# A change to a kernel

A Trainium2 kernel in raw Bass. Each change is traced through the code before it is run; then its result is given, and at the end why.

## The inputs

From the reference program:

~~~python
D_MODEL = 2048
BATCH = 1
SEQ = 256
DEPTH = 2
CHUNK = 64
N_MIXERS = 2
N_A = (DEPTH + 1) // 2
N_B = DEPTH // 2
RMS_EPS = 1e-6
A_HEAD = 64
A_HEADS = D_MODEL // A_HEAD
A_DECAY_LORA = max(32, int(round(1.8 * D_MODEL ** 0.5 / 32)) * 32)
A_AAA_LORA = max(32, int(round(1.8 * D_MODEL ** 0.5 / 32)) * 32)
A_MV_LORA = max(32, int(round(1.3 * D_MODEL ** 0.5 / 32)) * 32)
A_GATE_LORA = max(32, int(round(0.6 * D_MODEL ** 0.8 / 32)) * 32)
A_GN_EPS = A_HEAD * 1e-5
B_HEADS = 16
B_HEAD_DIM = 128
B_KV_RANK = 512
B_IDX_HEADS = 8
B_IDX_DIM = 128
TOPK_MAX = 256
Q_BLOCK = 128
B_Q_W = B_HEADS * B_HEAD_DIM
B_QI_W = B_IDX_HEADS * B_IDX_DIM
B_IN_W = B_Q_W + B_KV_RANK + B_QI_W + B_IDX_DIM + B_IDX_HEADS
B_SCALE = B_HEAD_DIM ** -0.5
B_IDX_W_SCALE = (B_IDX_HEADS ** -0.5) * (B_IDX_DIM ** -0.5)
D_FF = ((8 * D_MODEL // 3 + 255) // 256) * 256
kernel_name = 'hybrid_rwkv7_dsa_adaln_encoder'
~~~

The reference program's inputs, by name, type and shape:

~~~text
x: float32 [1, 256, 2048]
c: float32 [1, 2048]
ada_w: float32 [2, 2048, 12288]
ada_b: float32 [2, 12288]
a_mu: float32 [1, 6, 2048]
a_w_rkv: float32 [1, 3, 2048, 2048]
a_w0: float32 [1, 2048]
a_w1: float32 [1, 2048, 96]
a_w2: float32 [1, 96, 2048]
a_a0: float32 [1, 2048]
a_a1: float32 [1, 2048, 96]
a_a2: float32 [1, 96, 2048]
a_v0: float32 [0, 2048]
a_v1: float32 [0, 2048, 64]
a_v2: float32 [0, 64, 2048]
a_g1: float32 [1, 2048, 256]
a_g2: float32 [1, 256, 2048]
a_k_k: float32 [1, 2048]
a_k_a: float32 [1, 2048]
a_r_k: float32 [1, 32, 64]
a_ln_w: float32 [1, 2048]
a_ln_b: float32 [1, 2048]
a_w_o: float32 [1, 2048, 2048]
b_w_in: float32 [1, 2048, 3720]
b_kv_norm: float32 [1, 512]
b_kidx_norm: float32 [1, 128]
b_w_uk: float32 [1, 16, 128, 512]
b_w_uv: float32 [1, 16, 512, 128]
b_w_o: float32 [1, 2048, 2048]
f_w1: float32 [2, 2048, 5632]
f_w3: float32 [2, 2048, 5632]
f_w2: float32 [2, 5632, 2048]
final_norm: float32 [2048]
~~~

## The kernel

This version passes the check below. Parts that the changes do not touch are left out, as marked.

~~~python
from contextlib import ExitStack
import concourse.bass as bass
from concourse import mybir
P = 128
T = 256
D = 2048
KT = D // P
FF = 5632
FT = FF // P
HD = 64
C = 64
NC = T // C
COLS = 256
UK = 4
UNIT = UK * COLS
RAW, SPL = 8, 4
# ... lines 17 to 33 left out
MUL, ADD, SUB, MAX = ALU.mult, ALU.add, ALU.subtract, ALU.max
# ... lines 35 to 41 left out
ARMED = frozenset(LINEAR_ARMED + HEADS_ARMED)
def one(name):
    return 1 if name in ARMED else 0
# ... lines 45 to 51 stand in the diff
        self.small = prog.small
    def dve_start(self, dve):
        pass
    def dve_end(self, dve):
        pass
    def act(self, act, i, g, used):
        self.small_out(act, i, g, used)
    def small_out(self, act, i, g, used):
        p = self.p
        act.wait_ge(p.s("unit_used"), i * 8 + used)
        act.wait_ge(p.s(f"group_taken{g}"), i + (self.c0 + 1))
        p.nc.scalar.activation(self.small[:, g], p.ps[:, 2 * g:2 * g + 2, T:2 * T], ACT.Copy).then_inc(p.s(f"small_out{g}"), 1)
    def halves_added(self, dve, i, g, out):
        p = self.p
        dve.wait_ge(p.s(f"small_out{g}"), i + (self.c0 + 1))
        p.nc.vector.tensor_tensor(out, p.ps[:, 2 * g:2 * g + 2, 0:T], self.small[:, g], ADD).then_inc(p.s(f"group_taken{g}"), 1)
class Normed:
    def __init__(self, prog, shift, scale):
        self.p, self.shift, self.scale = prog, shift, scale
        self.n0, self.t0, self.a0 = prog.norms, prog.normed, KT * prog.acts
        self.x0 = prog.gateds
        prog.norms += 1
        prog.normed += KT
        prog.acts += 1
# ... lines 76 to 80 left out
        for piece in (self.shift, self.scale):
# ... lines 82 to 84 left out
    def first(self, dve, k):
# ... lines 86 to 88 left out
        at = 16 * self.scale + k
# ... lines 90 to 94 left out
        at = 16 * self.shift + k
# ... lines 96 to 99 left out
        at = 16 * self.shift + k
        p.nc.vector.scalar_tensor_tensor(p.act_lo[:, k, :], p.nt[:, k % 4, :], p.mod[:, at:at + 1],
                                         p.act_hi[:, k, :].bitcast(F32), ADD, SUB).then_inc(p.s("act_ready"), 1)
class Mixed:
    def __init__(self, prog, mu, dst):
        self.p, self.mu, self.hi, self.lo = prog, mu, dst[:, :, 0, :], dst[:, :, 1, :]
        self.m0, self.a0 = prog.mixes, KT * prog.acts
        prog.mixes += KT
        prog.acts += 1
# ... lines 109 to 129 left out
    def first(self, dve, k):
# ... lines 131 to 143 left out
    def pe_wait(self, pe, tiles):
        pe.wait_ge(self.p.s("act_ready"), self.a0 + tiles)
    def beside_act(self, act, i, g):
        for b in range(2):
            self.m1(act, i * 4 + (2 * g + b), b)
        for b in range(2):
            self.copy(act, i * 4 + (2 * g + b), 2 * g + b)
    def beside_dve(self, dve, i, g):
        for b in range(2):
            k = i * 4 + (2 * g + b)
            dve.wait_ge(self.p.s("act_ready"), k + (self.a0 - 3))
            self.mix(dve, k, b, self.p.mixf[:, 2 * g + b:2 * g + b + 1, :])
        for b in range(2):
            self.low(dve, i * 4 + (2 * g + b), 2 * g + b)
class MixedWhole:
    def __init__(self, prog, inputs):
        self.p, self.inputs, self.m0 = prog, inputs, prog.mixes
        prog.mixes += KT * len(inputs)
# ... lines 162 to 177 left out
    def beside_act(self, act, i, g):
        for mu, tiles, k, step, c in self.steps(i, g):
            self.act_one(act, mu, k, step, c)
    def beside_dve(self, dve, i, g):
        for mu, tiles, k, step, c in self.steps(i, g):
            self.dve_one(dve, mu, tiles, k, step, c)
class ToScratch(Evac):
    has_pool = True
    def __init__(self, prog, quantity, n):
        super().__init__(prog)
        self.q, self.n = quantity, n
    def dve(self, dve, i, g, used):
        p = self.p
        if not (isinstance(i, int) and i + self.c0 == 0):
            dve.wait_ge(p.s(f"stored{g}"), i * 16 + 16 * self.c0)
        self.halves_added(dve, i, g, p.stg[g][:])
    def pool(self, pool):
        p = self.p
        with pool.Fori(0, self.n) as i:
            for g in range(2):
                pool.wait_ge(p.s(f"group_taken{g}"), i + (self.c0 + 2))
                pool.dma_start(p.scr[self.q, bass.ds(i * 4 + 2 * g, 2)].rearrange("m p t -> p m t"),
                               p.stg[g][:]).then_inc(p.s(f"stored{g}"), 16)
class AddGated(Evac):
# ... lines 202 to 216 stand in the diff
        if not self.squares:
# ... lines 218 to 225 stand in the diff
        self.halves_added(dve, i, g, p.gsum[:, g])
        dve.wait_ge(p.s(f"group_taken{g}"), i + (self.c0 + 2))
        for b in range(2):
            m = i * 4 + (2 * g + b)
            last = p.nc.vector.scalar_tensor_tensor(p.x[:, bass.ds(m, 1), :], p.gsum[:, g, b:b + 1, :],
                                                    p.mod[:, bass.ds(m + 16 * self.gate, 1)], p.x[:, bass.ds(m, 1), :], MUL, ADD)
# ... lines 232 to 240 stand in the diff
        self.c = prog.glus
        prog.glus += n
    def act(self, act, i, g, used):
        p, nc, s = self.p, self.p.nc, self.p.s
        self.small_out(act, i, g, used)
        if g == 0:
            act.wait_ge(s("group_taken0"), i + (self.c0 + 2))
            act.wait_ge(s("hidden"), i + (self.c + 1))
            nc.scalar.activation(p.sig[:], p.sgt[:], ACT.Sigmoid).then_inc(s("sigmoid"), 1)
        else:
            act.wait_ge(s("hidden"), i + (self.c + 2))
            nc.scalar.activation(p.hid_hi[:, bass.ds(i * 2, 2), :], p.hf[:], ACT.Copy).then_inc(s("hid_hi"), 1)
    def dve(self, dve, i, g, used):
# ... lines 254 to 257 left out
        else:
            dve.wait_ge(s("sigmoid"), i + (self.c + 1))
            nc.vector.tensor_tensor(p.sgt[:], p.sgt[:], p.sig[:], MUL).then_inc(s("silu"), 1)
            dve.wait_ge(s("hid_lo"), i + (self.c + 1))
            self.halves_added(dve, i, 1, p.hf[:])
            dve.wait_ge(s("silu"), i + (self.c + 1))
            dve.wait_ge(s("group_taken1"), i + (self.c0 + 2))
            nc.vector.tensor_tensor(p.hf[:], p.sgt[:], p.hf[:], MUL).then_inc(s("hidden"), 1)
            dve.wait_ge(s("hidden"), i + (self.c + 2))
            dve.wait_ge(s("hid_hi"), i + (self.c + 1))
            nc.vector.tensor_tensor(p.hid_lo[:, bass.ds(i * 2, 2), :], p.hf[:], p.hid_hi[:, bass.ds(i * 2, 2), :].bitcast(F32),
                                    SUB).then_inc(s("hid_lo"), 1)
    def pe_wait(self, pe, tiles):
        pe.wait_ge(self.p.s("hid_lo"), self.c + 1 + (tiles + 1) // 2)
class ToProj(Evac):
    def __init__(self, prog):
        super().__init__(prog)
        self.small = prog.small_beside_proj
    def dve(self, dve, i, g, used):
        p = self.p
        self.halves_added(dve, i, g, p.proj[:, bass.ds(i * 4 + 2 * g, 2), :])
    def dve_end(self, dve):
        p = self.p
        for g in range(2):
            dve.wait_ge(p.s(f"group_taken{g}"), p.cgs_of_proj)
# ... lines 283 to 293 stand in the diff
        self.s0, self.p0, self.c0 = p.split_units, p.pairs, p.cgs
        p.split_units += 8 * n
        p.pairs += n
        p.cgs += n
        self.split_before, p.split_ahead = p.split_ahead, bool(following and "size" in following)
        self.ahead = following["size"] if p.split_ahead else None
        self.stretches, self.sums, at = [], {}, 0
        if p.rows_done is not None:
            self.sums[0], p.rows_done = p.take_piece(p.rows_done), None
        for lo, hi, a in ada:
# ... lines 304 to 315 left out
    def over(self, eng, lo, hi, body):
        if hi - lo == 1:
            body(lo)
# ... lines 319 to 324 stand in the diff
            p.load_unit(sp, u, self.phase["source"](0, u))
        def raw_pair(i, source, a, r):
            for u in range(RAW):
                if source is not None:
                    sp.wait_ge(s("unit_split"), i * 8 + (self.s0 + u + 1))
# ... lines 330 to 332 left out
        for lo, hi, a in self.stretches:
            self.over(sp, lo, min(hi, n - 1), lambda i: raw_pair(i, lambda i, u: self.phase["source"](i + 1, u), a, i - lo))
        lo, hi, a = self.stretches[-1]
        raw_pair(n - 1, (lambda i, u: self.following["source"](0, u)) if self.following else None, a, n - 1 - lo)
    def scalar(self, act):
        p, s0, p0, size, n = self.p, self.s0, self.p0, self.size, self.n
        prepare, evac = self.prepare, self.evac
        for u in range(4):
# ... lines 341 to 348 stand in the diff
                for k in range(4 * u, 4 * u + 2):
                    prepare.high(act, k)
        if prepare:
# ... lines 352 to 357 stand in the diff
                p.split_hi(act, i, u, s0, p0, size)
            if piece is not None:
                p.ada_row_out(act, *piece)
# ... lines 361 to 363 left out
        def body(i, piece=None):
            half(i, piece)
            for u in range(4):
                p.split_hi(act, i + 1, u, s0, p0, size)
# ... lines 368 to 378 stand in the diff
        self.over(act, at, n - 1, body)
        half(n - 1, self.sums.get(n - 1))
# ... lines 381 to 387 stand in the diff
        p, s0, size, n = self.p, self.s0, self.size, self.n
# ... lines 389 to 396 stand in the diff
                else:
                    for k in range(4 * u - 2, 4 * u):
                        prepare.low(dve, k)
                for k in range(4 * u, 4 * u + 4):
                    prepare.first(dve, k)
                    if k >= 4 * u + 2:
                        prepare.low(dve, k - 2)
        if prepare:
# ... lines 405 to 410 stand in the diff
                for u in range(4, 7):
                    p.split_lo(dve, i, u, s0, size)
                if piece is not None:
# ... lines 414 to 424 left out
                for u in range(4):
                    if a is not None and u == 3:
                        p.ada_add(dve, a, i - lo, 1)
                    if not tail:
# ... lines 429 to 439 stand in the diff
            if hi == n and first < n:
                body(n - 1, True)
        evac.dve_end(dve)
    def tensor(self, pe):
        p, s, n, kt = self.p, self.p.s, self.n, self.kt
# ... lines 445 to 451 stand in the diff
                    u = 4 * g + q
                    if u == 5 and piece is not None:
                        p.ada_turn(pe, *piece)
# ... lines 455 to 478 stand in the diff
    has_pool = True
    inner = ((0, (0, 1), 8, 96, (4,), 1), (2, (2, 3, 4, 5), 4, 256, (6, 7), 2), (1, (6, 7), 8, 96, (5,), 3))
    groups = [(q, n + t) for n in range(0, 8, 2) for q in range(2) for t in range(2)] + [(2, n) for n in range(8)]
    first = 4
    def __init__(self, prog, following):
        self.p, self.following = prog, following
        self.p0, self.n0, self.units, self.c0 = prog.pairs, prog.natives, prog.split_units, prog.cgs
        self.m0 = prog.mixes - 2 * KT
        prog.pairs += 2
        prog.natives += 16
        self.mixed = MixedWhole(prog, [(4, prog.lmix[1])])
        I = prog.i
        self.w2, self.a2, self.g2 = I["a_w2"][0], I["a_a2"][0], I["a_g2"][0].rearrange("(k p) n -> p k n", p=P)
        self.taken_first, self.groups_taken = len(self.groups) - 8, 3 + len(self.groups)
# ... lines 493 to 503 left out
    def sync(self, sp):
        p, s = self.p, self.p.s
        for u in range(RAW):
            sp.wait_ge(s("native_used"), self.n0 + u + 1)
# ... lines 508 to 530 left out
        p, nc, s, ps = self.p, self.p.nc, self.p.s, self.p.ps
# ... lines 532 to 561 left out
        p, nc, s, ps = self.p, self.p.nc, self.p.s, self.p.ps
# ... lines 563 to 580 left out
    def tensor(self, pe):
        p, nc, s, ps = self.p, self.p.nc, self.p.s, self.p.ps
        for n, units, kt, cols, banks, done in self.inner:
            for u in units:
                pe.wait_ge(s(f"unit_loaded{u}"), 16 * (self.p0 + 1))
                w = p.raw[:, u, 0:kt * cols].rearrange("p (k n) -> p k n", k=kt)
                k0 = (u - units[0]) * kt
# ... lines 588 to 603 left out
class Prologue:
    has_pool = True
    slots = 6
    rows_bank, sums_bank = (7, 5, 7, 5), 4
    units = [(q, piece, kk) for q in range(4) for kk in range(4) for piece in range(2)]
    last = 2
# ... lines 610 to 613 left out
    def __init__(self, prog, mixed, first):
# ... lines 615 to 617 left out
        I = prog.i
# ... lines 619 to 646 left out
    def pe_wait(self, pe, tiles):
        self.mixed.pe_wait(pe, tiles)
    def sync(self, sp):
        p, s, I = self.p, self.p.s, self.p.i
# ... lines 651 to 655 left out
        for n, (q, piece, kk) in enumerate(self.units):
# ... lines 657 to 721 left out
    def scalar(self, act):
        p, nc, s, ps = self.p, self.p.nc, self.p.s, self.p.ps
        act.wait_ge(s("c_loaded"), 16)
        nc.scalar.activation(p.tmp[:, 0, 0:KT], p.sc[:], ACT.Sigmoid).then_inc(s("first_scalar"), 1)
# ... lines 726 to 733 left out
        for k in range(KT):
            if k >= 2:
                self.after_square(act, k - 2)
            nc.scalar.activation(p.tmp[:, k % 2, :], p.x[:, k, :], ACT.Square).then_inc(s("first_scalar"), 1)
        p.rstd_from_sums(act, 0)
        for q in range(3):
# ... lines 740 to 746 stand in the diff
            nc.scalar.activation(p.hpad[:, k, 1:T + 1], p.hpad[:, k, 1:T + 1], ACT.Identity, scale=p.mod[:, 16 + k:17 + k],
                                 bias=p.mod[:, k:k + 1]).then_inc(s("first_scalar"), 1)
# ... lines 749 to 757 left out
    def vector(self, dve):
        p, nc, s, ps = self.p, self.p.nc, self.p.s, self.p.ps
        self.after_scalar(dve, "sigmoid", 1)
        nc.vector.tensor_tensor(p.sc[:], p.sc[:], p.tmp[:, 0, 0:KT], MUL).then_inc(s("first_vector"), 1)
        self.after_turn(dve, 0)
        for n, (t, r, at) in enumerate(self.tables):
# ... lines 764 to 771 left out
        for piece in range(1, 12, 3):
            at = slice(PV_ADA + 16 * piece, PV_ADA + 16 * piece + 16)
            nc.vector.tensor_scalar(p.pv[:, at], p.pv[:, at], 1.0, None, ADD).then_inc(s("first_vector"), 1)
# ... lines 775 to 792 left out
        q, piece, kk = self.units[n]
# ... lines 794 to 808 left out
        for piece in range(2):
# ... lines 810 to 827 left out
        q, piece, kk = self.units[n]
# ... lines 829 to 838 left out
    def row_out(self, act, q):
        p = self.p
        self.after_part(act, 8 * q + 7)
        if q:
            act.wait_ge(p.s("ada_summed"), q)
        p.nc.scalar.activation(p.stg[1][0:1].rearrange("p a t -> p (a t)"), p.ps[0:1, self.rows_bank[q], :], ACT.Copy).then_inc(p.s("row_out"), 1)
    def sums(self, pe, q):
# ... lines 846 to 857 left out
    def squares(self, pe, ks):
# ... lines 859 to 863 left out
    def tensor(self, pe):
        p, nc, s, ps = self.p, self.p.nc, self.p.s, self.p.ps
        pe.wait_ge(s("made"), self.ident_made)
        pe.wait_ge(s("rows_loaded"), 16 * len(self.rows))
        for n, (t, r, at) in enumerate(self.tables):
# ... lines 869 to 882 left out
        for n in range(1, len(self.units) - self.last, 2):
            self.part(pe, n)
            if n % 8 == 1 and n > 1:
                self.sums(pe, n // 8 - 1)
            if n in (1, 3):
                self.squares(pe, range(8) if n == 1 else range(8, KT))
# ... lines 889 to 901 stand in the diff
class IndexKey:
    has_pool = True
    def __init__(self, prog, following):
        self.p, self.following = prog, following
        self.s0, self.p0 = prog.split_units, prog.pairs
        prog.split_units += 8
        prog.pairs += 1
        self.n = 2 * 136
        self.rows, prog.rows_done = prog.take_piece(prog.rows_done), None
    def sync(self, sp):
        p = self.p
        sp.wait_ge(p.s("cleared"), 1)
        for u in range(RAW):
            sp.wait_ge(p.s("unit_split"), self.s0 + u + 1)
            p.load_unit(sp, u, self.following["source"](0, u))
    def scalar(self, act):
        p = self.p
        act.wait_ge(p.s("cleared"), 1)
        for u in range(RAW):
            p.split_hi(act, 0, u, self.s0, self.p0, self.n)
        act.wait_ge(p.s("unit_used"), self.s0 + 8)
        p.nc.scalar.activation(p.small_beside_proj[:, 0], p.ps[:, 4:6, T:2 * T], ACT.Copy).then_inc(p.s("key_small"), 1)
        p.ada_row_out(act, *self.rows)
    def vector(self, dve):
        p = self.p
        dve.wait_ge(p.s("cleared"), 1)
# ... lines 928 to 941 left out
        pool.sem_inc(self.p.s("cleared"), 1)
class Attention:
    has_pool = False
# ... lines 945 to 947 left out
    def __init__(self, prog):
        self.p = prog
        self.n = HEADS // 2
        self.units = prog.split_units
        self.rows = 160
        prog.rows_done = 10
# ... lines 954 to 957 left out
    def pe_wait(self, pe, tiles):
        pe.wait_ge(self.p.s("o_lo"), tiles + 1)
# ... lines 960 to 970 left out
    def scalar(self, act):
        p, nc, s, ps, A = self.p, self.p.nc, self.p.s, self.p.ps, self.p.A
        nc.scalar.preload_act_table_set("natural_log_exp_and_others")
        for c in (4, 0, 1, 2, 3):
# ... lines 975 to 981 left out
            src = p.proj[:, 16 + c, :] if c < 4 else p.kiw[:, 0, :]
# ... lines 983 to 988 left out
        for kt in range(2):
# ... lines 990 to 1012 left out
        def body(i, more):
# ... lines 1014 to 1042 left out
    def vector(self, dve):
        p, nc, s, ps, A = self.p, self.p.nc, self.p.s, self.p.ps, self.p.A
# ... lines 1045 to 1069 left out
        for n in range(TOPK // 8):
            for qt in range(2):
                src = (p.wrk if n else p.sco)[:, qt, 0:width[qt]]
# ... lines 1073 to 1075 left out
            for qt in range(2):
                src = (p.wrk if n else p.sco)[:, qt, 0:width[qt]]
# ... lines 1078 to 1111 left out
    def tensor(self, pe):
        p, nc, s, ps, A = self.p, self.p.nc, self.p.s, self.p.ps, self.p.A
# ... lines 1114 to 1122 left out
        for kt in range(2):
# ... lines 1124 to 1156 left out
        def body(i, more):
# ... lines 1158 to 1192 left out
class Final:
    has_pool = False
    def __init__(self, prog):
        self.p, self.n0, self.x0 = prog, prog.norms, prog.gateds
# ... lines 1197 to 1237 left out
class Stage:
    has_pool = False
    def __init__(self, sync, scalar, vector, tensor):
        self.sync, self.scalar, self.vector, self.tensor = sync, scalar, vector, tensor
class Program:
    def __init__(self, nc, ctx, ins, out):
# ... lines 1244 to 1247 left out
        self.pairs = 0
        self.cgs = 0
        self.natives = 0
# ... lines 1251 to 1258 stand in the diff
        self.spills = 0
        self.acts = 0
        self.ada_zeros = 0
# ... lines 1262 to 1267 left out
    def s(self, name):
        if name not in self.sems:
            self.sems[name] = self.nc.alloc_semaphore(name)
        return self.sems[name]
# ... lines 1272 to 1275 left out
    def arm(self, eng, names):
        for name in names:
            eng.sem_inc(self.s(name), 1)
    def layout(self):
        nc = self.nc
        at = [16512]
        def place(name, shape, dt=F32, offset=None):
            size = 4
# ... lines 1284 to 1291 left out
        self.whi, o_split = place("whi", [P, SPL, UNIT], F32R)
        self.wlo, _ = place("wlo", [P, SPL, UNIT], F32R)
# ... lines 1294 to 1302 left out
        self.hid_hi, self.hid_lo = self.hid[:, :, 0, :], self.hid[:, :, 1, :]
        o_hid2 = o_hid + KT * T * 4
        square = lambda name: place(name, [P, P])[0]
        self.ident, self.ones, self.blk = square("ident"), square("ones"), square("blk")
# ... lines 1307 to 1316 left out
        self.mod, _ = place("mod", [P, 192])
# ... lines 1318 to 1320 left out
        self.tmp, _ = place("tmp", [P, 2, T])
# ... lines 1322 to 1337 left out
        self.sqacc = v("sqacc", [P, 2, T], o_u + 8192)
# ... lines 1339 to 1347 left out
        def rw(name, shape):
            size = 4
# ... lines 1350 to 1391 left out
        self.ps = self.ctx.enter_context(nc.psum_tensor("ps", [P, 8, 512], F32))
        self.scr = nc.dram_tensor("scr", [6, KT, P, T], F32, kind="Internal").ap()
    def unit_sources(self, w, kt=UK):
        view = w.rearrange("(k p) n -> p k n", p=P)
        def source(i, u):
            g, q = u // 4, u % 4
            return view[:, q * kt:(q + 1) * kt, bass.ds(i * (2 * COLS) + g * COLS, COLS)], (kt, COLS)
        return source
# ... lines 1400 to 1413 left out
    def split_hi(self, act, i, u, s0, p0, n):
        act.wait_ge(self.s(f"unit_loaded{u}"), i * 16 + 16 * (p0 + 1))
        v = s0 + u - SPL + 1
        if not (isinstance(i, int) and i * 8 + v <= 0):
            act.wait_ge(self.s("unit_used"), i * 8 + v)
        self.nc.scalar.activation(self.whi[:, u % SPL, 0:n], self.raw[:, u, 0:n], ACT.Copy).then_inc(self.s("hi_ready"), 1)
    def split_lo(self, dve, i, u, s0, n):
# ... lines 1421 to 1427 stand in the diff
        for b, (c0, c1) in enumerate(blocks):
            o = self.ps[0:c1 - c0, banks[b], :]
            for kk in range(kt):
# ... lines 1431 to 1436 stand in the diff
        if len(src.shape) == 3:
            dst = dst.rearrange("p (k n) -> p k n", k=src.shape[1])
        sp.dma_start(dst, src).then_inc(self.s(f"ada_loaded{slot}"), 16)
# ... lines 1440 to 1445 left out
    def ada_zero(self, dve):
        self.ada_zeros += 1
        self.nc.vector.memset(self.ada_acc[:], 0.0).then_inc(self.s("ada_zeroed"), 1)
        dve.wait_ge(self.s("ada_zeroed"), self.ada_zeros)
    def ada_add(self, dve, a, r, j):
        dve.wait_ge(self.s(f"ada_loaded{j % 2}"), r * 16 + 16 * ((a - 32 + j) // 2 + 1))
        dve.wait_ge(self.s("ada_added"), r * 2 + (a + j))
        self.nc.vector.scalar_tensor_tensor(self.ada_acc[:], self.ada_ring[:, j % 2, :], self.sc[:, bass.ds(r * 2 + (a % 16 + j), 1)],
                                            self.ada_acc[:], MUL, ADD).then_inc(self.s("ada_added"), 1)
# ... lines 1455 to 1458 left out
    def ada_sum(self, pe, piece, n, r):
        pe.wait_ge(self.s("ada_added"), 16 * (piece + 1))
        if r > 1:
            pe.wait_ge(self.s("row_copied"), r - 1)
        for j in range(4):
            last = self.nc.tensor.matmul(self.ps[32 * j:32 * j + 32, 7, :], self.ones[:, 0:32], self.ada_acc[:, j * 512:(j + 1) * 512],
                                         start=True, stop=True, skip_group_check=True)
        last.then_inc(self.s("row_summed"), 1)
    def row_of(self, piece):
        return self.ada_acc[:, 0:512] if piece == 2 else self.row[:]
    def ada_row_out(self, act, piece, n, r):
        act.wait_ge(self.s("row_summed"), r)
        act.wait_ge(self.s("ada_summed"), n - 1)
        self.nc.scalar.activation(self.row_of(piece), self.ps[:, 7, :], ACT.Copy).then_inc(self.s("row_copied"), 1)
    def ada_turn(self, pe, piece, n, r):
        pe.wait_ge(self.s("row_copied"), r)
        pe.wait_ge(self.s("mod_ready"), n - 1)
        for m in range(4):
            last = self.nc.tensor.transpose(self.ps[:, 6, m * P:(m + 1) * P], self.row_of(piece)[:, m * P:(m + 1) * P], self.ident[:])
        last.then_inc(self.s("ada_summed"), 1)
    def ada_free(self, dve, piece, n, r):
        dve.wait_ge(self.s("row_summed"), r)
    def ada_finish(self, dve, piece, n, r):
        dve.wait_ge(self.s("ada_summed"), n)
        sl = slice(16 * piece, 16 * piece + 16)
        bias = self.pv[:, PV_ADA + 16 * piece:PV_ADA + 16 * piece + 16].rearrange("p (j m) -> p j m", j=4)
        sums = self.ps[:, 6, :].rearrange("p (m j r) -> p j m r", m=4, j=4)[:, :, :, 0]
        self.nc.vector.tensor_tensor(self.mod[:, sl].rearrange("p (j m) -> p j m", j=4), sums, bias, ADD).then_inc(self.s("mod_ready"), 1)
        self.mods[piece] = n
    def mod_wait(self, eng, piece):
# ... lines 1489 to 1497 stand in the diff
        act.wait_ge(s("sum_square"), n0 + 1)
        nc.scalar.activation(self.rstd[:], self.ps[:, 6, 0:T], ACT.Ln, scale=1.0 / D, bias=self.cst[:, 0:1]).then_inc(s("ln_ms"), 1)
        act.wait_ge(s("ln_ms"), n0 + 1)
        nc.scalar.activation(self.rstd[:], self.rstd[:], ACT.Exp, scale=-0.5).then_inc(s("rstd"), 1)
    def together(self, *phases):
        with self.nc.Block(no_gpsimd_drain=not any(p.has_pool for p in phases)) as block:
# ... lines 1504 to 1525 left out
    def rwkv(self, loras):
        nc, s, ps, R = self.nc, self.mixing_sem, self.ps, self.R
# ... lines 1528 to 1573 left out
        def sync(sp):
# ... lines 1575 to 1588 left out
            def body(i, more):
                for u in range(3 * LOADS // 4, LOADS):
                    ada(i, u)
                for u in range(2):
                    ada(i + 1, u)
                gates(i)
                if more:
                    tiles(i + 2)
                for u in range(2, 3 * LOADS // 4):
                    ada(i + 1, u)
# ... lines 1599 to 1615 left out
        def scalar(act):
# ... lines 1617 to 1670 left out
            def evac(i, name, dst, b):
# ... lines 1672 to 1714 left out
            gate = loras.taken_first
# ... lines 1716 to 1908 left out
        def tensor(pe):
# ... lines 1910 to 1933 left out
            def pairs(j, q, b, lhsT):
# ... lines 1935 to 2055 left out
            gate = loras.taken_first
# ... lines 2057 to 2080 left out
    def ffn(self, layer, pieces, following):
        I = self.i
# ... lines 2083 to 2085 left out
        phases = []
        for t0, nt in runs:
            def up(i, u, t0=t0):
# ... lines 2089 to 2092 left out
        linears, up = [], None
        for n, (phase, pairs, kt) in enumerate(phases):
            after = phases[n + 1][0] if n + 1 < len(phases) else following
# ... lines 2096 to 2102 stand in the diff
        return linears
    def ffn_first(self, layer):
        w1, w3 = (self.i[n][layer].rearrange("(k p) n -> p k n", p=P) for n in ("f_w1", "f_w3"))
# ... lines 2106 to 2115 stand in the diff
                return (w1 if u < 2 else a1)[:, (u % 2) * 8:(u % 2 + 1) * 8, :], (8, 96)
            return g1[:, (u - 2) * 4:(u - 1) * 4, :], (4, 256)
        w_o = dict(source=self.unit_sources(I["a_w_o"][0]))
        halves = (self.act, self.hid, self.act)
        mixed = Mixed(self, 0, halves[0])
        arriving = Prologue(self, mixed, rkv[0])
        phases, before = [arriving], arriving
        for q in range(3):
# ... lines 2124 to 2130 stand in the diff
        for name in ("squared", "square_added", "sums_zeroed", "x_added", "normed", "sigmoid", "silu", "hid_hi", "cleared", "row_summed", "row_copied"):
            self.s(name)
        self.together(*phases)
        if self.stop in (1, 2):
            return
        local = self.mixing_only | {"first_rows_stored", "rows_stored", "gate_stored", "lora_in", "lora_out",
                                    "lora_taken", "native_used"} | set(PROLOGUE_ONLY)
# ... lines 2138 to 2151 stand in the diff
        phases.append(heads)
        phases.append(Linear(self, b_w_o, 4, self.ffn_first(1), hid, None, AddGated(self, 8, True), [(1, 4, 176)], ready=heads))
        phases += self.ffn(1, [[(1, 6, 182)]] + [()] * 5, None)
# ... lines 2155 to 2179 left out
~~~

## The check

Each version is built for the chip and then run in the instruction-level simulator with its race detector on. The run must end, and the outputs must be finite and agree with the reference within bounds. A version can fail by a data race, a semaphore race, a deadlock, NaN or inf, wrong values, a read of memory that it has not written, or a refusal by the build. The simulator fills memory that was never written with NaN and refuses most reads of bytes that still belong to an earlier tile.

## Change 1, to the kernel above

~~~diff
--- before.py
+++ after.py
@@ -45,7 +45,7 @@
 def chunks(ap):
     return ap.rearrange("p (c t) -> p c t", c=NC)
 class Evac:
-    has_pool = False
+    has_pool, by_tile = False, False
     def __init__(self, prog):
         self.p = prog
         self.c0 = prog.cgs
@@ -202,15 +202,19 @@
     def __init__(self, prog, gate, squares=False):
         super().__init__(prog)
         self.gate, self.squares = gate, squares
+        self.by_tile = squares
         self.g0 = prog.gateds
-        prog.gateds += 8
+        prog.gateds += 9 if squares else 8
         if squares:
-            self.q0 = prog.squares
-            prog.squares += 8
+            self.n = 4
+            self.q0, self.d0 = prog.squares, prog.square_sums
+            self.norm = prog.square_sums // 7
+            prog.squares += 9
+            prog.square_sums += 7
     def dve_start(self, dve):
         if self.squares:
             self.p.nc.vector.memset(self.p.sqacc[:], 0.0).then_inc(self.p.s("sums_zeroed"), 1)
-            dve.wait_ge(self.p.s("sums_zeroed"), self.q0 // 8 + 1)
+            dve.wait_ge(self.p.s("sums_zeroed"), self.norm + 1)
         self.p.mod_wait(dve, self.gate)
     def act(self, act, i, g, used):
         self.small_out(act, i, g, used)
@@ -218,8 +222,8 @@
             return
         p = self.p
         act.wait_ge(p.s("x_added"), i * 2 + (self.g0 + g + 1))
-        if not (isinstance(i, int) and i * 2 + self.q0 + g == 0):
-            act.wait_ge(p.s("square_added"), i * 2 + (self.q0 + g))
+        if not (isinstance(i, int) and i * 2 + self.d0 + g == 0):
+            act.wait_ge(p.s("square_added"), i * 2 + (self.d0 + g))
         p.nc.scalar.activation(p.tmp[:], p.x[:, bass.ds(i * 4 + 2 * g, 2), :], ACT.Square).then_inc(p.s("squared"), 1)
     def dve(self, dve, i, g, used):
         p = self.p
@@ -232,9 +236,29 @@
         last.then_inc(p.s("x_added"), 1)
         if self.squares:
             dve.wait_ge(p.s("squared"), i * 2 + (self.q0 + g + 1))
-            if not (isinstance(i, int) and i * 2 + self.q0 + g == 0):
-                dve.wait_ge(p.s("square_added"), i * 2 + (self.q0 + g))
+            if not (isinstance(i, int) and i * 2 + self.d0 + g == 0):
+                dve.wait_ge(p.s("square_added"), i * 2 + (self.d0 + g))
             p.nc.vector.tensor_tensor(p.sqacc[:], p.sqacc[:], p.tmp[:], ADD).then_inc(p.s("square_added"), 1)
+    def last_act(self, act):
+        p = self.p
+        act.wait_ge(p.s("square_added"), self.d0 + 7)
+        for b in range(2):
+            act.wait_ge(p.s("x_added"), self.g0 + 8 + b)
+            p.nc.scalar.activation(p.tmp[:, b, :], p.x[:, 4 * self.n - 2 + b, :], ACT.Square).then_inc(p.s("squared"), 1)
+        act.sem_inc(p.s("small_out1"), 1)
+        act.sem_inc(p.s("group_taken1"), 1)
+    def last_dve(self, dve, used):
+        p = self.p
+        for b in range(2):
+            m = 4 * self.n - 2 + b
+            gate, x = p.mod[:, 16 * self.gate + m:16 * self.gate + m + 1], p.x[:, m, :]
+            if b == 0:
+                dve.wait_ge(p.s("tile_done"), self.norm + 1)
+            else:
+                dve.wait_ge(p.s("unit_used"), (self.n - 1) * 8 + used)
+            p.nc.vector.scalar_tensor_tensor(x, p.ps[:, 2 + b, 0:T], gate, x, MUL, ADD).then_inc(p.s("half_gated"), 1)
+            dve.wait_ge(p.s("half_gated"), 2 * self.norm + b + 1)
+            p.nc.vector.scalar_tensor_tensor(x, p.ps[:, 2 + b, T:2 * T], gate, x, MUL, ADD).then_inc(p.s("x_added"), 1)
 class Glu(Evac):
     def __init__(self, prog, n):
         super().__init__(prog)
@@ -283,11 +307,20 @@
         dve.wait_ge(p.s("cleared"), 1)
         p.arm(dve, HEADS_ARMED)
         dve.sem_inc(p.s("proj_done"), 1)
+class Order:
+    def __init__(self, units):
+        self.units = units
+    def source(self, source):
+        return lambda i, u: source(i, self.units[u] if isinstance(i, int) and i == 0 else u)
+    def done(self, g):
+        return max(n for n, u in enumerate(self.units) if u // 4 == g) + 1
+GROUPS_LAST = Order((0, 4, 1, 5, 2, 6, 3, 7))
+ENTRY = Order((0, 1, 2, 4, 5, 6, 3, 7))
 class Linear:
     def __init__(self, prog, phase, n, following, act_src, prepare=None, evac=None, ada=(), kt=UK, first_loaded=RAW, beside=(),
-                 ready=None, arriving=None):
+                 ready=None, arriving=None, order=None):
         p = self.p = prog
-        self.arriving = arriving
+        self.arriving, self.order = arriving, order
         self.phase, self.n, self.following, self.act_src, self.prepare, self.evac = phase, n, following, act_src, prepare, evac
         self.kt, self.first_loaded, self.beside, self.ready = kt, first_loaded, beside, ready
         self.has_pool, self.size = evac.has_pool, kt * COLS
@@ -319,6 +352,10 @@
         elif hi > lo:
             with eng.Fori(lo, hi) as i:
                 body(i)
+    def split_beside(self, u):
+        if self.prepare and self.order:
+            return {2: (3,), 3: (4, 5)}.get(u, ())
+        return (u,) if u == 3 or not self.split_before else ()
     def sync(self, sp):
         p, s, n = self.p, self.p.s, self.n
         for u in range(self.first_loaded, RAW):
@@ -341,8 +378,8 @@
             if prepare and u:
                 for k in range(4 * u - 2, 4 * u):
                     prepare.high(act, k)
-            if u == 3 or not self.split_before:
-                p.split_hi(act, 0, u, s0, p0, size)
+            for v in self.split_beside(u):
+                p.split_hi(act, 0, v, s0, p0, size)
             if prepare:
                 if u == 0:
                     prepare.act_head(act)
@@ -352,6 +389,9 @@
             for k in range(KT - 2, KT):
                 prepare.high(act, k)
         if self.arriving:
+            self.arriving.last_row_act(act)
+            for u in range(4, 6):
+                p.split_hi(act, 0, u, s0, p0, size)
             self.arriving.last_quarter_act(act)
         def half(i, piece=None):
             for u in range(4, 8):
@@ -368,11 +408,28 @@
             evac.act(act, i, 1, s0 + 8)
             for m in self.beside:
                 m.beside_act(act, i, 1)
-        if s0 == 0:
+        def ordered(piece=None):
+            for u in range(6, 8):
+                p.split_hi(act, 0, u, s0, p0, size)
+            if piece is not None:
+                p.ada_row_out(act, *piece)
+            for u in range(2):
+                p.split_hi(act, 1, u, s0, p0, size)
+            evac.act(act, 0, 0, s0 + self.order.done(0))
+            for m in self.beside:
+                m.beside_act(act, 0, 0)
+            for u in range(2, 4):
+                p.split_hi(act, 1, u, s0, p0, size)
+            evac.act(act, 0, 1, s0 + self.order.done(1))
+            for m in self.beside:
+                m.beside_act(act, 0, 1)
+        if self.order:
+            ordered(self.sums.get(0))
+        elif s0 == 0:
             body(0)
-        at = 0 if s0 else 1
+        at = 1 if self.order or s0 == 0 else 0
         for b in sorted(self.sums):
-            if b < n - 1:
+            if at <= b < n - 1:
                 self.over(act, at, b, body)
                 body(b, self.sums[b])
                 at = b + 1
@@ -381,7 +438,10 @@
         if self.ahead:
             for u in range(3):
                 p.split_hi(act, n, u, s0, p0, self.ahead)
-        evac.act(act, n - 1, 1, s0 + 8)
+        if evac.by_tile:
+            evac.last_act(act)
+        else:
+            evac.act(act, n - 1, 1, s0 + 8)
         for m in self.beside:
             m.beside_act(act, n - 1, 1)
     def vector(self, dve):
@@ -389,8 +449,8 @@
         prepare, evac = self.prepare, self.evac
         evac.dve_start(dve)
         for u in range(4):
-            if u == 3 or not self.split_before:
-                p.split_lo(dve, 0, u, s0, size)
+            for v in self.split_beside(u):
+                p.split_lo(dve, 0, v, s0, size)
             if prepare:
                 if u == 0:
                     prepare.dve_head(dve)
@@ -405,6 +465,8 @@
             for k in range(KT - 2, KT):
                 prepare.low(dve, k)
         if self.arriving:
+            self.arriving.last_rows_dve(dve)
+            p.split_lo(dve, 0, 4, s0, size)
             self.arriving.last_quarter_dve(dve)
         for lo, hi, a in self.stretches:
             def body(i, tail=False, piece=None):
@@ -429,11 +491,42 @@
                         p.split_lo(dve, i + 1, u, s0, size)
                     elif self.ahead and u < 3:
                         p.split_lo(dve, n, u, s0, self.ahead)
-                evac.dve(dve, i, 1, s0 + 8)
+                if tail and evac.by_tile:
+                    evac.last_dve(dve, s0 + 8)
+                else:
+                    evac.dve(dve, i, 1, s0 + 8)
                 for m in self.beside:
                     m.beside_dve(dve, i, 1)
+            def ordered(piece=None):
+                done = self.order.done
+                for u in range(5 if self.arriving else 6, 7):
+                    p.split_lo(dve, 0, u, s0, size)
+                if piece is not None:
+                    p.ada_free(dve, *piece)
+                if a is not None:
+                    if a % 16 == 0:
+                        p.ada_zero(dve)
+                    p.ada_add(dve, a, 0, 0)
+                p.split_lo(dve, 0, 7, s0, size)
+                if piece is not None:
+                    p.ada_finish(dve, *piece)
+                for u in range(2):
+                    p.split_lo(dve, 1, u, s0, size)
+                evac.dve(dve, 0, 0, s0 + done(0))
+                for m in self.beside:
+                    m.beside_dve(dve, 0, 0)
+                p.split_lo(dve, 1, 2, s0, size)
+                if a is not None:
+                    p.ada_add(dve, a, 0, 1)
+                p.split_lo(dve, 1, 3, s0, size)
+                evac.dve(dve, 0, 1, s0 + done(1))
+                for m in self.beside:
+                    m.beside_dve(dve, 0, 1)
             first = lo
-            if lo in self.sums or (a is not None and a % 16 == 0):
+            if self.order and lo == 0:
+                ordered(self.sums.get(0))
+                first = 1
+            elif lo in self.sums or (a is not None and a % 16 == 0):
                 body(lo, lo == n - 1, self.sums.get(lo))
                 first = lo + 1
             self.over(dve, first, min(hi, n - 1), lambda i: body(i))
@@ -445,7 +538,28 @@
         prepare, ready = self.prepare, self.ready
         if prepare:
             prepare.pe_head(pe)
-        def body(i, piece=None, starts=False):
+        def ordered(piece=None):
+            for n, u in enumerate(self.order.units):
+                g, q = u // 4, u % 4
+                if n == 2 and self.arriving:
+                    self.arriving.last_rows_pe(pe)
+                if q == 0:
+                    pe.wait_ge(s(f"group_taken{g}"), self.c0 + 1)
+                if n == 5 and piece is not None:
+                    p.ada_turn(pe, *piece)
+                pe.wait_ge(s("unit_split"), self.s0 + n + 1)
+                if prepare and n == 0:
+                    p.multiply_ready(pe, prepare.a0, n, kt, 4 * kt, self.act_src, (2 * g, 2 * g + 1)).then_inc(s("unit_used"), 1)
+                    continue
+                if prepare:
+                    pe.wait_ge(s("act_ready"), prepare.a0 + kt * (q + 1))
+                if ready:
+                    ready.pe_wait(pe, kt * (q + 1))
+                p.multiply(n, kt, kt * q, 4 * kt, COLS, ((0, P), (P, 2 * P)), self.act_src,
+                           (2 * g, 2 * g + 1)).then_inc(s("unit_used"), 1)
+                if n == 3 and piece is not None:
+                    p.ada_sum(pe, *piece)
+        def body(i, piece=None, starts=False, ends=False):
             for g in range(2):
                 pe.wait_ge(s(f"group_taken{g}"), i + (self.c0 + 1))
                 for q in range(4):
@@ -455,24 +569,29 @@
                     pe.wait_ge(s("unit_split"), i * 8 + (self.s0 + u + 1))
                     if prepare and g == 0:
                         pe.wait_ge(s("act_ready"), prepare.a0 + kt * (q + 1))
-                    if self.arriving and g == 0 and q == 3 and starts:
-                        self.arriving.last_quarter_pe(pe)
                     if ready and g == 0 and starts:
                         ready.pe_wait(pe, kt * (q + 1))
                     p.multiply(u, kt, kt * q, 4 * kt, COLS, ((0, P), (P, 2 * P)), self.act_src,
-                               (2 * g, 2 * g + 1)).then_inc(s("unit_used"), 1)
+                               (2 * g, 2 * g + 1), "tile_done" if ends and u == 7 else None).then_inc(s("unit_used"), 1)
                 if g == 0 and piece is not None:
                     p.ada_sum(pe, *piece)
         at = 0
-        if ready or 0 in self.sums:
+        if self.order:
+            ordered(self.sums.get(0))
+            at = 1
+        elif ready or 0 in self.sums:
             body(0, self.sums.get(0), True)
             at = 1
         for b in sorted(self.sums):
             if b:
                 self.over(pe, at, b, body)
-                body(b, self.sums[b])
+                body(b, self.sums[b], ends=self.evac.by_tile and b == n - 1)
                 at = b + 1
-        self.over(pe, at, n, body)
+        if self.evac.by_tile and at < n:
+            self.over(pe, at, n - 1, body)
+            body(n - 1, ends=True)
+        else:
+            self.over(pe, at, n, body)
     def pool(self, pool):
         self.evac.pool(pool)
 class Loras:
@@ -740,7 +859,8 @@
             self.quarter_act(act, q)
     def quarter_act(self, act, q):
         p, nc, s, m = self.p, self.p.nc, self.p.s, self.mixed
-        self.row_out(act, q)
+        if q < 3:
+            self.row_out(act, q)
         self.after_vector(act, "normed", KT)
         act.wait_ge(s("mod_ready"), q + 1)
         for k in (4 * q, 4 * q + 2):
@@ -889,13 +1009,16 @@
                 if n == 3:
                     self.after_square(pe, KT - 1)
                     pe.sem_inc(s("sum_square"), 1)
+    def last_row_act(self, act):
+        self.row_out(act, 3)
     def last_quarter_act(self, act):
         self.quarter_act(act, 3)
-    def last_quarter_dve(self, dve):
+    def last_rows_dve(self, dve):
         for n in range(len(self.units) - self.last, len(self.units), 2):
             self.add_part(dve, n)
+    def last_quarter_dve(self, dve):
         self.quarter_dve(dve, 3)
-    def last_quarter_pe(self, pe):
+    def last_rows_pe(self, pe):
         for n in range(len(self.units) - self.last + 1, len(self.units), 2):
             self.part(pe, n)
         self.sums(pe, 3)
@@ -1251,8 +1374,7 @@
         self.norms = 0
         self.normed = 0
         self.split_ahead = False
-        self.squares_at = [0, 8, 16, 24, 32]
-        self.squares = 0
+        self.squares = self.square_sums = 0
         self.glus = 0
         self.gateds = 0
         self.mixes = 0
@@ -1421,7 +1543,7 @@
         dve.wait_ge(self.s("hi_ready"), i * 8 + (s0 + u + 1))
         self.nc.vector.tensor_tensor(self.wlo[:, u % SPL, 0:n], self.raw[:, u, 0:n],
                                      self.whi[:, u % SPL, 0:n].bitcast(F32), SUB).then_inc(self.s("unit_split"), 1)
-    def multiply(self, u, kt, k0, ktotal, cols, blocks, src, banks):
+    def multiply(self, u, kt, k0, ktotal, cols, blocks, src, banks, tile_done=None):
         last = None
         hi = self.whi[:, u % SPL, 0:kt * cols].rearrange("p (k n) -> p k n", k=kt)
         lo = self.wlo[:, u % SPL, 0:kt * cols].rearrange("p (k n) -> p k n", k=kt)
@@ -1431,6 +1553,18 @@
                 k = k0 + kk
                 self.nc.tensor.matmul(o, hi[:, kk, c0:c1], src[:, k].rearrange("p a t -> p (a t)"), start=k == 0, stop=False)
                 last = self.nc.tensor.matmul(o[:, T:2 * T], lo[:, kk, c0:c1], src[:, k, 0, :], start=False, stop=k == ktotal - 1)
+            if tile_done and b == 0:
+                last.then_inc(self.s(tile_done), 1)
+        return last
+    def multiply_ready(self, pe, a0, u, kt, ktotal, src, banks):
+        hi = self.whi[:, u % SPL, 0:kt * COLS].rearrange("p (k n) -> p k n", k=kt)
+        lo = self.wlo[:, u % SPL, 0:kt * COLS].rearrange("p (k n) -> p k n", k=kt)
+        for k in range(kt):
+            pe.wait_ge(self.s("act_ready"), a0 + k + 1)
+            for b in range(2):
+                o, c = self.ps[:, banks[b], :], slice(b * P, (b + 1) * P)
+                self.nc.tensor.matmul(o, hi[:, k, c], src[:, k].rearrange("p a t -> p (a t)"), start=k == 0, stop=False)
+                last = self.nc.tensor.matmul(o[:, T:2 * T], lo[:, k, c], src[:, k, 0, :], start=False, stop=k == ktotal - 1)
         return last
     def ada_load(self, sp, src, slot):
         dst = self.ada_ring[:, slot]
@@ -1489,9 +1623,12 @@
         if piece in self.mods:
             eng.wait_ge(self.s("mod_ready"), self.mods[piece])
     def sum_squares(self, pe, n0):
-        pe.wait_ge(self.s("square_added"), self.squares_at[n0])
+        pe.wait_ge(self.s("square_added"), 7 * n0)
         for b in range(2):
-            last = self.nc.tensor.matmul(self.ps[:, 6, 0:T], self.ones[:], self.sqacc[:, b, :], start=b == 0, stop=b == 1)
+            self.nc.tensor.matmul(self.ps[:, 6, 0:T], self.ones[:], self.sqacc[:, b, :], start=b == 0, stop=False)
+        for b in range(2):
+            pe.wait_ge(self.s("squared"), 9 * n0 - 1 + b)
+            last = self.nc.tensor.matmul(self.ps[:, 6, 0:T], self.ones[:], self.tmp[:, b, :], start=False, stop=b == 1)
         last.then_inc(self.s("sum_square"), 1)
     def rstd_from_sums(self, act, n0):
         nc, s = self.nc, self.s
@@ -2096,7 +2233,7 @@
             if n % 2 == 0:
                 prepare = None if n else Normed(self, 6 * layer + 3, 6 * layer + 4)
                 up = Glu(self, pairs)
-                linears.append(Linear(self, phase, pairs, after, self.act, prepare, up, pieces[n]))
+                linears.append(Linear(self, phase, pairs, after, self.act, prepare, up, pieces[n], order=None if n else GROUPS_LAST))
             else:
                 linears.append(Linear(self, phase, pairs, after, self.hid, None, AddGated(self, 6 * layer + 5, n == 5),
                                       pieces[n], kt, ready=up))
@@ -2106,10 +2243,11 @@
         def up(i, u):
             q = u % 4
             return (w1 if u < 4 else w3)[:, q * UK:(q + 1) * UK, bass.ds(i * COLS, COLS)], (UK, COLS)
-        return dict(source=up, size=UNIT)
+        return dict(source=GROUPS_LAST.source(up), size=UNIT)
     def build(self):
         I = self.i
         rkv = [dict(source=self.unit_sources(I["a_w_rkv"][0, q]), size=UNIT) for q in range(3)]
+        rkv[0]["source"] = ENTRY.source(rkv[0]["source"])
         w1, a1, g1 = (I[n][0].rearrange("(k p) n -> p k n", p=P) for n in ("a_w1", "a_a1", "a_g1"))
         def lora_inner(i, u):
             if u < 2 or u >= 6:
@@ -2124,7 +2262,7 @@
             after = Mixed(self, (2, 3)[q], halves[q + 1]) if q < 2 else MixedWhole(self, [(1, self.lmix[0]), (5, self.lmix[2])])
             phases.append(Linear(self, rkv[q], 4, rkv[q + 1] if q < 2 else dict(source=lora_inner), halves[q], None,
                                  ToScratch(self, q, 4), ([(2, 4, 32)], [(0, 4, 36)], [(0, 2, 44)])[q], beside=(after,), ready=before,
-                                 arriving=None if q else arriving))
+                                 arriving=None if q else arriving, order=None if q else ENTRY))
             before = after
         loras = Loras(self, w_o)
         phases += [loras, self.rwkv(loras)]
@@ -2138,14 +2276,14 @@
         self.nc.clear_and_free_semaphores([self.sems.pop(n) for n in sorted(local)])
         hid = self.hid
         w_in = I["b_w_in"][0]
-        dsa_in = dict(source=self.unit_sources(w_in[:, 0:3584]), size=UNIT)
+        dsa_in = dict(source=GROUPS_LAST.source(self.unit_sources(w_in[:, 0:3584])), size=UNIT)
         tail_view = w_in.rearrange("(k p) n -> p k n", p=P)
         dsa_tail = dict(source=lambda i, u: (tail_view[:, 2 * u:2 * u + 2, 3584:3720], (2, 136)))
         b_w_o = dict(source=self.unit_sources(I["b_w_o"][0]))
         phases = [Linear(self, w_o, 4, self.ffn_first(0), hid, None, AddGated(self, 2, True), [(0, 4, 80)], first_loaded=EARLY)]
         phases += self.ffn(0, [[(1, 5, 88), (5, 8, 96)], [(0, 4, 102)], [(0, 1, 110), (1, 8, 112)], [(0, 1, 126), (1, 4, 128)],
                                [(0, 5, 134), (5, 6, 144)], [(0, 1, 146)]], dsa_in)
-        phases.append(Linear(self, dsa_in, 7, dsa_tail, self.act, Normed(self, 6, 7), ToProj(self), [(1, 7, 148)]))
+        phases.append(Linear(self, dsa_in, 7, dsa_tail, self.act, Normed(self, 6, 7), ToProj(self), [(1, 7, 148)], order=GROUPS_LAST))
         phases.append(IndexKey(self, b_w_o))
         self.cgs_of_proj = self.cgs + 1
         heads = Attention(self)
~~~

### Trace

1. Hunks in diff order.
 - `Evac` gains `by_tile`. `AddGated` with squares counts 9 for `x_added` and `squared`, and 7 for `square_added`.
 - `act`/`dve` index `square_added` by `d0`. `last_act`/`last_dve` are new: `tmp`, `x`, banks 2 and 3, `tile_done`, `half_gated`.
 - `Order` permutes the units of pair 0. `split_beside` moves the splits of units 3 to 5.
 - `Linear.scalar`, `vector` and `tensor` gain `ordered` and the by-tile tail.
 - `Prologue` splits its last quarter into row work and the rest.
 - `multiply` gets `tile_done`; `multiply_ready` is new.
 - `sum_squares` adds two matmuls over `tmp`.
 - Sources of `rkv[0]`, `ffn_first` and `dsa_in` are permuted.

2. Do loads and multiplies agree? `Order.source` maps slot u to `units[u]` only for int i equal to 0. Pair 0 of every ordered phase is loaded as `following["source"](0, u)` or by the prologue, which receives `rkv[0]` after its source is replaced. Later pairs use `i + 1`, either an int of at least 1 or a loop value. `ffn` may define an unpermuted `up` of its own, but `first_loaded=RAW` leaves it nothing to load for pair 0; the predecessor's `ffn_first` does that.
 ENTRY by position: (g0,q0),(g0,q1),(g0,q2),(g1,q0),(g1,q1),(g1,q2),(g0,q3),(g1,q3). `multiply(n, kt, kt*q, ...)` takes split slot n%4 and the right k0. `done(0)=7`, `done(1)=8`. GROUPS_LAST gives 7 and 8 as well. Each group starts at k 0 in its own banks (0,1 or 2,3), so neither `first_mm` clears the other's bits. The evacuation of banks 0,1 may overlap position 7, which writes banks 2,3.

3. Split ring in a prepared, ordered phase. Units 0 to 2 were split ahead. Unit 3 needs `unit_used` s0; unit 4 needs s0+1; unit 5 needs s0+2. Can this cycle? Scalar reaches units 4 and 5 after `high` 10 and 11. These need the `first` calls that Vector makes in its u=2 trip, before its own `split_lo` 4. PE position 0 needs `act_ready` a0+1..4 and position 1 needs a0+4, `unit_split` s0+2 and `group_taken1` c0+1. Vector has issued lows 0 to 9 by then. Positions 0 and 1 therefore finish and release the splits. Units 6 and 7 follow in `ordered`, needing s0+3 and s0+4; position 2 needs a0+8 and position 3 the same, all produced. No cycle here, and `hi_ready`/`unit_split` rise in unit order.

4. Next pair in `ordered`. `split_hi(1,0..3)` waits for s0+5, 6, 7, 8. PE reaches 8 without any new `group_taken`, so Scalar's splits do not depend on a later evacuation. Vector's `split_lo(1,2..3)` comes after `evac.dve(0,0)`; Scalar's counterpart comes after `evac.act(0,0)`, whose Glu wait for `group_taken0` is met by that Vector call.

5. Entry phase, s0=0. Units 0 to 3 are split. Scalar then does `row_out(3)`, which waits for part 31 and `ada_summed` 3. PE has positions 0 and 1 first, with `act_ready` 4 and 8 from quarters 0 and 1, then `part(31)`. `sums(2)` ran at n=25. `sums(3)` follows `row_out(3)` and Vector's `add_part(30)`, now ahead of `split_lo` 4. `split_hi` 4 and 5 need `unit_used` 1 and 2, already reached. Positions 2 to 4 need splits up to 5 units and tiles up to 12. Position 5 needs split 6 of the count (unit 5), which Vector does after quarter 3. Position 6 alone needs tile 16. The bodies of `part` and `sums` are left out; the printed call order keeps add, part, row, sums. Closes as far as shown.

6. By-tile tail, n=4, first norm (g0 base, q0=0, d0=0). Pairs 0 to 2 give six, pair 3 group 0 gives the seventh of `x_added`, `squared` and `square_added`. `last_dve` b=0: `tile_done` 1 marks bank 2 complete, because it sits on the last matmul of block 0 of unit 7, and MATMULs complete in program order (the Trainium skill, "TensorE: Matmul & The Clock Gate"). PE is then writing bank 3, Vector reading bank 2: different banks. b=1 waits for `unit_used` at (n-1)*8+s0+8.

7. Is the same-engine dependency on x guarded? The first op increments `half_gated`, and Vector waits for 2*norm+b+1 before the second reads x. For norm 0 those are 1 and 2; for norm 3, 7 and 8. Operands: one PSUM tensor, one SBUF tensor and a [P,1] scalar. That respects the single PSUM tensor input which "PSUM — Partial Sum Buffer" allows. Columns 0:T and T:2T are the two halves which the old path added.

8. `last_act` waits for `square_added` d0+7, so `tmp` is free, then for `x_added` g0+8 and g0+9, matching the second op of each tile. Are `small_out1` and `group_taken1` still complete? Both are raised once by Scalar after it has seen g0+9, meaning both PSUM reads of bank 3 ended. A sequencer increment is no completion signal for Scalar's squares, but it is not used as one: that of `group_taken1` releases banks 2,3, whose readers were on Vector. Does a second incrementing engine race? Vector's previous `group_taken1` was waited for by Vector before `x_added`, and its next needs `small_out1` raised later by Scalar, after PE used the released bank. Ordered.

9. `tile_done` count: `ends` is true only for pair n-1. Loop `over(pe, at, n-1)` followed by `body(n-1, ends=True)` gives one per norm; when b equals n-1 the sums branch gives it. Vector's tail trip is always `body(n-1, True)`.

10. `sum_squares`, n0=1: `square_added` 7, `squared` 8 then 9. n0=4: 28, 35, 36. There are four squaring phases (w_o, ffn 0, b_w_o, ffn 1), matching norms 1 to 4 after the prologue's. Is `tmp` overwritten while PE reads it? Scalar's next `tmp` square comes after `rstd_from_sums`, which waits for `sum_square`. The four matmuls accumulate in bank 6 with one start and one stop. Omission of tiles 14 and 15 from `sqacc` is compensated by `tmp`.

11. Adas: ordered phases have `a` None for pair 0 (stretches begin at 2 or 1) so the duplicated ada code is idle there. Final and Normed's waits on `x0` are left out; `gateds` grows by 9, equal to the increments, so an end count stays right.

12. Weighing. No fault is found. The riskiest access is Vector's read of bank 2 in `last_dve` beside PE's unit 7, closed by `dve.wait_ge(p.s("tile_done"), self.norm + 1)`. The next is the early release of banks 2,3, closed by `act.wait_ge(p.s("x_added"), self.g0 + 8 + b)`. Hidden prologue bodies leave some doubt. The forecast is that the version passes.

Verdict before the run: it passes the check (chance of passing: 84 in 100).

### Result

The version failed with a semaphore race.

~~~text
SemaphoreRace: PE (I-19274) increments semaphore 185:tile_done from 0 to 1 but is not ordered after Pool (I-11586), which cleared it: on hardware the increment may land before that and be discarded.
~~~

## Trying a fix

The message says that PE's increment of `tile_done`, semaphore 185, from 0 to 1 is not ordered after the clear of that semaphore by Pool. `s()` allocates a name at its first use. The change first uses `tile_done` and `half_gated` in the `w_o` phase, after `clear_and_free_semaphores` has returned the mixing numbers, so `tile_done` likely received one of those. Nothing makes PE wait for Pool's clear before `multiply` increments it. The loop over `"squared", "square_added", ...` in `build` reserves such late names before the first `together`; the change left its two new names out. They need numbers that the clear never touches, or increments and waits ordered after the clear. Adding both there supplies the former without a new wait; `half_gated`, incremented by Vector, carries the same slip.

~~~diff
--- before.py
+++ after.py
@@ -2267,5 +2267,6 @@
         loras = Loras(self, w_o)
         phases += [loras, self.rwkv(loras)]
-        for name in ("squared", "square_added", "sums_zeroed", "x_added", "normed", "sigmoid", "silu", "hid_hi", "cleared", "row_summed", "row_copied"):
+        for name in ("squared", "square_added", "sums_zeroed", "x_added", "normed", "sigmoid", "silu", "hid_hi", "cleared", "row_summed", "row_copied",
+                     "tile_done", "half_gated"):
             self.s(name)
         self.together(*phases)
~~~

Both names get numbers before the mixing phases and are not among the printed names in `local`, so Pool's clear should no longer touch them. Counts and waits stay as they were. Two more semaphores are live during mixing, which could exhaust the supply. The run stopped at the first `tile_done`, so a later fault in the tail or in `sum_squares` may still be hidden. A pass is likely. Chance of passing: 84 in 100.

The patched version passed the check.

The run confirms that naming both semaphores in the early loop removes the race; the patched version was not run on a chip. It cures the fault: the clear no longer reaches these names, and no wait was added. It gives up two numbers during mixing, where the supply sufficed. The earlier message did not name `half_gated`, and no run tested its entry alone. The message says that Pool had cleared the number of `tile_done`; which of the freed names held that number before is not shown.

## Why change 1 failed

What decides the case is that an increment which a clear of its semaphore must not discard has to be ordered after that clear; the rule comes from the message. Before the change, the names of the same `AddGated` code, such as `squared` and `x_added`, were protected by being requested before the clear.

The Trainium skill's architecture page states that engines run in parallel and synchronize only through semaphores, so a chip is exposed too. A discarded increment would leave `dve.wait_ge(p.s("tile_done"), self.norm + 1)` one short and hang Vector (not run). No wait in the changed version excludes it.

The trace in hindsight. No step visited allocation. Step 1 listed `tile_done` and `half_gated` as new, and step 9 found one `tile_done` increment per norm, assuming that a new name starts at zero on an untouched semaphore. Step 7 did the same for `half_gated`. The per-norm counts are right but say nothing about a clear.

The printed code of `build` showed the gap, whereas step 12 put the remaining doubt on hidden prologue bodies. It cited `dve.wait_ge(p.s("tile_done"), self.norm + 1)` as the closing line, but that wait relies on an increment which a clear may discard. Reading the loop of names against the names that the change adds would have found it.

Step 5 is also wrong that position 6 alone needs tile 16: in `ordered` the line `ready.pe_wait(pe, kt * (q + 1))` runs for both groups, so position 7 (unit 7, q=3) waits for it too. That is harmless, since position 6 has already waited. The patched version passed with the counts of steps 7 and 9 unchanged.

To carry over. When a change adds a semaphore name that is used after the clear to a program that allocates names on first use and clears and frees some midway, find where the name is first requested, and check that either it is allocated before the free and is not among the names freed, or its increments and waits are ordered after the clear.
